# A change to a kernel

A Trainium2 kernel in raw Bass. Each change is traced through the code before it is run; then its result is given, and at the end why.

## The inputs

From the reference program:

~~~python
D_MODEL = 1024
BATCH = 1
SEQ = 256
DEPTH = 1
DEC_BATCH = 8
DEC_SEQ = 4
PAST_LEN = 2048
PAGE_SIZE = 128
LRU_WIDTH = D_MODEL
LRU_HEADS = 16
LRU_HEAD_DIM = LRU_WIDTH // LRU_HEADS
CONV_WIDTH = 4
LRU_C = 8.0
POOL_WIDTH = D_MODEL
POOL_WINDOWS = (2, 4, 8, 16)
POOL_GROUPS = len(POOL_WINDOWS)
POOL_GROUP_DIM = POOL_WIDTH // POOL_GROUPS
POOL_BUF = max(POOL_WINDOWS) - 1
N_EXPERTS = 32
TOP_K = 4
D_EXPERT = D_MODEL
SWIGLU_LIMIT = 7.0
SWIGLU_ALPHA = 1.702
PLE_DIM = 256
EPS = 1e-6
IN_COLS = LRU_WIDTH + POOL_WIDTH + 2 * D_MODEL
kernel_name = "hybrid_rglru_pool_moe_decode_step"
~~~

The reference program's inputs, by name, type and shape:

~~~text
x_prompt: float32 [1, 256, 1024]
x_sample: float32 [8, 4, 1024]
p_prompt: float32 [1, 1, 256, 256]
p_sample: float32 [1, 8, 4, 256]
state_lru_h: float32 [1, 8, 1024]
state_conv: float32 [1, 8, 3, 1024]
state_pool: float32 [1, 8, 15, 1024]
g_mix: float32 [1, 1024]
w_in: float32 [1, 1024, 4096]
conv_w: float32 [1, 4, 1024]
conv_b: float32 [1, 1024]
w_rg_a: float32 [1, 16, 64, 64]
b_rg_a: float32 [1, 1024]
w_rg_x: float32 [1, 16, 64, 64]
b_rg_x: float32 [1, 1024]
lru_lambda: float32 [1, 1024]
pool_w: float32 [1, 4, 256, 256]
pool_scale: float32 [1, 1024]
w_proj_a: float32 [1, 1024, 1024]
w_proj_b: float32 [1, 1024, 1024]
w_out: float32 [1, 1024, 1024]
g_moe: float32 [1, 1024]
w_router: float32 [1, 1024, 32]
b_router: float32 [1, 32]
w_gate_up: float32 [1, 32, 1024, 2048]
b_gate_up: float32 [1, 32, 2048]
w_down: float32 [1, 32, 1024, 1024]
b_down: float32 [1, 32, 1024]
g_ple: float32 [1, 1024]
w_ple_gate: float32 [1, 1024, 1024]
w_ple: float32 [1, 256, 1024]
g_ple_post: float32 [1, 1024]
g_final: float32 [1024]
~~~

## The kernel

This version passes the check below. Parts that the changes do not touch are left out, as marked.

~~~python
from contextlib import ExitStack
import concourse.bass as bass
from concourse import mybir
ALU = mybir.AluOpType
ACT = mybir.ActivationFunctionType
AX = mybir.AxisListType
F32 = mybir.dt.float32
BF16 = mybir.dt.bfloat16
I32 = mybir.dt.int32
U32 = mybir.dt.uint32
P = 128
D = 1024
KC = D // P
SEQ = 256
DB, DS = 8, 4
NTOK = SEQ + DB * DS
TT = 3
ROWS = [128, 128, 32]
TAIL = 48
CONV = 4
PB = 15
PG = 4
WIN = [2, 4, 8, 16]
HIST = DB * (PB + 1 + CONV - 1)
PLE = 256
EPS = 1e-6
NE = 32
TOPK = 4
CAP = 64
PASSES = -(-NTOK // CAP)
NCH = NE * PASSES
LIMIT, ALPHA = 7.0, 1.702
XA_W = (CONV - 1) + SEQ + DB * (CONV - 1 + DS)
# ... lines 34 to 40 stand in the diff
CHUNK_BANK = {"gate": 0, "hT": 0, "xT": 1, "up": 1, "x": 2, "out": 2}
B_S, B_Y = 3, [4, 5, 6]
PAIRS = NE // 2
GATE_LOADS, SMALL_LOADS = 4, 3
GU_PIECES, PIECES = KC // 2, KC // 2 + 2
BIAS_PARTS = 3
BIAS_ROWS = BIAS_PARTS * NE
V_GMIX, V_CW, V_CB, V_BRA, V_BRX, V_LAM, V_PS, V_GMOE, V_GPLE = 0, 8, 40, 48, 56, 64, 72, 80, 88
NVEC = 96
def front_pieces():
    uses, turn = [0] * SLOTS, {}
    for w, j, s in FRONT:
        turn[(w, j)] = (s, uses[s])
        uses[s] += 1
    return turn
# ... lines 56 to 63 stand in the diff
    def take(name, bank=None):
        if bank is None:
            bank = ring[at[0] % 4]
            at[0] += 1
        turns[name] = (bank, uses[bank])
        uses[bank] += 1
    for c in range(KC - 1):
        take(("uT", c), [0, 1, 2, 7, 3, 4, 5][c])
    take("vec0", 6)
    take("rstd", 6)
    take(("uT", KC - 1), 0)
    take("vec1", 6)
    at[0] = 1
# ... lines 77 to 91 stand in the diff
                take(("state", i, h))
        if w == "a":
            for t in range(TT):
                take(("pT", t))
        for c in range(KC):
            take((w, c))
    for t in range(TT):
        for half in range(2):
            take(("out", half, t))
        for h in range(2):
            if t:
                take(("xT", t - 1, h))
    take("logits")
    for h in range(2):
        take(("xT", TT - 1, h))
    take(("ple", 0, 0), 3)
    take(("ple", 0, 1), 4)
    take("rank")
    for i, name in enumerate([("ple", 2, 0), ("ple", 2, 1), ("ple", 1, 0), ("ple", 1, 1)]):
        take(name, 5 + i if i < 2 else 3 + i - 2)
    return turns, uses
def plan_tail():
    names = []
    for kind in ("x2T", "pg"):
        names += [(kind, t, h) for t in range(TT) for h in range(2)]
    return {name: (n % 8, n // 8) for n, name in enumerate(names)}
def chunk_turn(kind, n):
    turn = {"gate": 0, "hT": 1, "xT": 0, "up": 1, "x": -1, "out": 2}[kind]
    return CHUNK_BANK[kind], (max(0, 2 * n + turn) if isinstance(n, int) else n * 2 + turn)
# ... lines 121 to 124 left out
def hybrid_layer(nc, x_prompt, x_sample, p_prompt, p_sample, state_lru_h, state_conv, state_pool,
# ... lines 126 to 132 left out
    with ctx:
        def sb(name, shape, dt=F32):
            return ctx.enter_context(nc.sbuf_tensor(name, shape, dt))
        def sem(name):
            return ctx.enter_context(nc.semaphore(name))
        ps = ctx.enter_context(nc.psum_tensor("ps", [P, 8, 512], F32))
        ring = sb("ring", [P, SLOTS, KC, 512])
        x_tok = sb("x_tok", [P, TT, D])
        u_tok = sb("u_tok", [P, TT, D])
        work = sb("work", [P, 5, KC * NTOK])
        uT, ya, yb, ga, gb = (work[:, i, :].rearrange("p (c t) -> p c t", c=KC) for i in range(5))
        ident = sb("ident", [P, P])
        before = sb("before", [P, P], BF16)
# ... lines 146 to 148 left out
        gate_a = sb("gate_a", [P, KC, P])
# ... lines 150 to 158 left out
        hist_pool, hist_h, hist_conv = (hist[:, :, a:b] for a, b in
                                        ((0, DB * PB), (DB * PB, P), (P, HIST)))
        tail_a = sb("tail_a", [P, KC, TAIL])
        tail_b = sb("tail_b", [P, KC, TAIL])
        xa = sb("xa", [P, 2, 2 * XA_W])
        mixed = sb("mixed", [P, 2, NTOK])
        inv_count = sb("inv_count", [P, PB])
        stat = sb("stat", [P, 5, 4, TT])
        root_spare = sb("root_spare", [P, TT])
        sig_spare = sb("sig_spare", [P, TT])
        logits = sb("logits", [P, TT, NE])
# ... lines 170 to 173 left out
        chosen = sb("chosen", [P, TT, NE])
        member = sb("member", [P, TT, NE], BF16)
        comb = sb("comb", [P, TT, NE])
# ... lines 177 to 181 left out
        flat_u = u_tok[:].rearrange("p t d -> p (t d)")
        flat_x = x_tok[:].rearrange("p t d -> p (t d)")
        xc, r_, i_, a_ = (flat_u[:, k * 2 * XC_W:(k + 1) * 2 * XC_W].rearrange("p (c w) -> p c w", c=2)
                          for k in range(4))
        xb, s1, s2 = (flat_x[:, k * 2 * XB_W:(k + 1) * 2 * XB_W].rearrange("p (c w) -> p c w", c=2)
                      for k in range(3))
        raw_hist = work[:, 3, 0:D]
        raw_conv = work[:, 3, D:2 * D]
        raw_vec = work[:, 4, 0:P]
# ... lines 191 to 199 stand in the diff
        ple = flat_w[:, 5 * KC * NTOK - TT * D:5 * KC * NTOK].rearrange("p (t d) -> p t d", t=TT)
        g_post = gate_x[:].rearrange("p c w -> p (c w)")
# ... lines 202 to 209 stand in the diff
        up = flat_w[:, 1024:1536]
        sg = flat_w[:, 1536:2048]
        sel = flat_w[:, 2048:2048 + TT * CAP].rearrange("p (t s) -> p t s", s=CAP)
        hT = gate_a[:].rearrange("p c w -> p (c w)")[:, 0:KC * CAP].rearrange("p (c s) -> p c s", s=CAP)
        x_rows = gate_a[:].rearrange("p c w -> p (c w)")[:, 512:1024]
        used = poolw[:].rearrange("p a b c -> p (a b c)")
        o_pair = used[:, 0:D]
        sel_w = used[:, D:D + TT * P].rearrange("p (t s) -> p t s", t=TT)
        sel_wT = used[:, D + TT * P:D + 2 * TT * P].rearrange("p (t s) -> p t s", t=TT)
        old_hist = hist[:].rearrange("p c w -> p (c w)")
        onehot = old_hist[:, 0:TT * TOPK * NE].rearrange("p (t k e) -> p t k e", t=TT, k=TOPK)
        weighted = old_hist[:, 384:384 + TT * TOPK * NE].rearrange("p (t k e) -> p t k e", t=TT, k=TOPK)
# ... lines 222 to 227 left out
        landed = [sem(f"ring_landed{s}") for s in range(SLOTS)]
# ... lines 229 to 233 left out
        vec_landed = [sem(f"vec_landed{i}") for i in range(2)]
        hist_landed = sem("hist_landed")
        gates_landed = sem("gates_landed")
        small_landed = sem("small_landed")
# ... lines 238 to 245 stand in the diff
        decay_gated = sem("decay_gated")
        square_ready = sem("square_ready")
        mult_ready = sem("mult_ready")
        h_scanned = sem("h_scanned")
        ya_ready = sem("ya_ready")
        mixed_ready = sem("mixed_ready")
        merged_ready = sem("merged_ready")
        x_back = sem("x_back")
        state_stored = sem("state_stored")
# ... lines 255 to 263 left out
        bias_cast = sem("bias_cast")
        bias_rest = sem("bias_rest")
        bias_landed = sem("bias_landed")
# ... lines 267 to 284 left out
        roots = [sem(f"roots{g}") for g in range(5)]
        lam_set = sem("lam_set")
        stat_set = sem("stat_set")
# ... lines 288 to 290 left out
        def tok(t):
            return slice(t * P, t * P + ROWS[t])
# ... lines 293 to 295 left out
        def quarter(q):
            rows = ring[:, MOE_SLOT[q // 2], :, :].rearrange("p a b -> p (a b)").rearrange("p (k c) -> p k c", k=4)
# ... lines 298 to 300 left out
        def column_half(name):
            t, half = (name[2], name[1]) if name[0] == "out" else (name[1], name[2])
            at = ROWS[t] * half if t == TT - 1 else 0
            return slice(at, at + ROWS[t])
        def wait_filled(eng, name):
            bank, turn = turns[name]
            eng.wait_ge(filled[bank], turn + 1)
            return bank
# ... lines 309 to 332 left out
        class Chain:
# ... lines 334 to 341 left out
            def link(self, ins):
                self.need(self(ins))
        FRONT_IN = {"in": w_in[0], "a": w_proj_a[0], "b": w_proj_b[0], "out": w_out[0]}
# ... lines 345 to 347 left out
        def load_vectors(eng, part):
            for at, v in shares[part]:
                rows = v.rearrange("a (c p) -> (a c) p", p=P) if v is not conv_w \
                    else v.rearrange("a k (c p) -> (a k c) p", p=P)
                eng.dma_start(raw_vec[at:at + rows.shape[0], :], rows).then_inc(vec_landed[part], 16)
        block = ctx.enter_context(nc.Block())
        @block.sync
        def _(sp):
            def piece(dst_slot, src):
                return sp.dma_start(ring[:, dst_slot, :, :], src.rearrange("(k p) c -> p k c", p=P))
            def front_piece_used(w, j):
                bank, turn = turns[last_product(w, j)]
                sp.wait_ge(filled[bank], turn + 1)
            for t in range(2):
                sp.dma_start(x_tok[:, t, :], x_prompt[0, P * t:P * t + P, :]).then_inc(x_landed[t], 16)
            sp.dma_start(x_tok[0:32, 2, :], x_sample.rearrange("b t d -> (b t) d")).then_inc(x_landed[2], 16)
            def half_piece(k0):
                rows = FRONT_IN["in"][P * k0:P * k0 + 4 * P, 0:512].rearrange("(k p) c -> p k c", p=P)
                return sp.dma_start(ring[:, FRONT[0][2], k0:k0 + 4, :], rows)
# ... lines 367 to 379 stand in the diff
                    sp.dma_start(brouter[:], b_router[0:1, :].partition_broadcast(P)).then_inc(small_landed, 16)
                if s in holder:
                    front_piece_used(*holder[s])
                piece(s, FRONT_IN[w][:, 512 * j:512 * j + 512]).then_inc(landed[s], 16)
# ... lines 384 to 386 left out
            def piece_used(q, n):
                if q == GU_PIECES - 1 or q == PIECES - 1:
                    chunk_filled(sp, "up" if q < GU_PIECES else "out", n - 1)
                else:
                    sp.wait_ge(piece_used_up[q], n)
            def expert_piece(q, e):
                if q < GU_PIECES:
                    src = gu_rows[bass.ds(e * D + 2 * P * q, 2 * P), :].rearrange("(p k) c -> p (k c)", k=2)
                else:
                    src = dn_rows[bass.ds(e * D + 4 * P * (q - GU_PIECES), 4 * P), :] \
                        .rearrange("(p k) c -> p (k c)", k=4)
                sp.dma_start(whole_piece(q), src).then_inc(piece_landed[q], 16)
# ... lines 399 to 401 left out
            with sp.Fori(1, NE) as e:
# ... lines 403 to 405 left out
            sp.wait_ge(passes_ready, 1)
            passes = sp.value_load(passes_i[0:1, 0:1], min_val=1, max_val=PASSES)
            with sp.If(passes > 1):
                with sp.Fori(1, passes) as c:
                    with sp.Fori(0, NE) as e:
                        for q in range(PIECES):
                            piece_used(q, c * NE + e)
                            expert_piece(q, e)
            for q in range(4):
                piece_used(q // 2, passes * NE)
                sp.dma_start(quarter(q), w_ple_gate[0][256 * q:256 * q + 256, :]
                             .rearrange("(k p) c -> p k c", p=P)).then_inc(t_landed, 16)
            for t in range(TT):
                sp.wait_ge(y_ready, t + 1)
                dst = y_prompt[0, P * t:P * t + P, :] if t < 2 else y_sample.rearrange("b t d -> (b t) d")
                sp.dma_start(dst, y_tok[0:ROWS[t], t, :]).then_inc(y_stored, 16)
            sp.wait_ge(y_stored, 16 * TT)
        @block.gpsimd
        def _(pool):
            nc.gpsimd.memset(ident[:], 0.0).then_inc(pool_step, 1)
            nc.gpsimd.memset(before[:], 1.0).then_inc(pool_step, 1)
            pool.wait_ge(pool_step, 2)
            nc.gpsimd.affine_select(out=ident[:], in_=ident[:], compare_op=ALU.not_equal, fill=1.0, base=0,
                                    pattern=[[-1, P]], channel_multiplier=1).then_inc(consts_set, 1)
            nc.gpsimd.affine_select(out=before[:], in_=before[:], compare_op=ALU.is_gt, fill=0.0, base=0,
                                    pattern=[[1, P]], channel_multiplier=-1).then_inc(consts_set, 1)
            nc.gpsimd.memset(ones[:], 1.0).then_inc(consts_set, 1)
            nc.gpsimd.iota(iota_cap[:], pattern=[[1, CAP]], base=0, channel_multiplier=0,
                           allow_small_or_imprecise_dtypes=True).then_inc(consts_set, 1)
# ... lines 435 to 446 stand in the diff
            pool.dma_start(x_tok[0:32, 2, :], x_sample.rearrange("b t d -> (b t) d")).then_inc(x_back, 16)
            wait_filled(pool, ("gate", 3, 3))
            wait_filled(pool, ("pool", 3, 1))
            for t in range(2):
                pool.dma_start(p_tok[:, t, :], p_prompt[0, 0, P * t:P * t + P, :]).then_inc(p_landed, 16)
            pool.dma_start(p_tok[0:32, 2, :], p_sample[0].rearrange("b t d -> (b t) d")).then_inc(p_landed, 16)
            pool.dma_start(wple, w_ple[0].rearrange("(k p) c -> p k c", p=P)).then_inc(p_landed, 16)
# ... lines 454 to 459 stand in the diff
            stores = [
                (conv_prompt[0, 0], state_z[13:16, 0, :]),
                (pool_prompt[0, 0], state_z[1:16, 1, :]),
                (h_prompt[0], state_h[15:16, :]),
            ]
            for b in range(DB):
                at = 16 + DS * b
                stores += [(conv_sample[0, b], state_z[at + 1:at + DS, 0, :]),
                           (pool_sample[0, b, PB - DS:PB, :], state_z[at:at + DS, 1, :]),
                           (h_sample[0, b:b + 1, :], state_h[at + DS - 1:at + DS, :])]
# ... lines 470 to 479 stand in the diff
                .then_inc(g_last_landed, 16)
            pool.wait_ge(g_last_landed, 16)
            pool.wait_ge(g_post_landed, 16)
            pool.wait_ge(gain_landed, 16)
            pool.wait_ge(p_landed, 16 * 4)
        @block.tensor
        def _(pe):
# ... lines 487 to 491 left out
            def turn_block(bank, col, src, rows, width=P):
                return pe.transpose(ps[0:width, bank, col:col + rows], src, ident[0:rows, 0:rows])
            def product(name, pairs, out, ready=None):
                b = begin(name)
                for k, (lhs, rhs) in enumerate(pairs):
                    if ready is not None:
# ... lines 498 to 500 left out
            def wait_piece(w, j):
                s, turn = piece_turn[(w, j)]
                pe.wait_ge(landed[s], 16 * (turn + 1))
                return s
            def channel_block(name, s, c, rhs):
                col = (c % 4) * P
                if name == ("z", z_order()[0]):
                    b = begin(name)
                    for k in range(KC):
                        if k % 4 == 0:
                            pe.wait_ge(first_landed, 16) if k == 0 else pe.wait_ge(landed[s], 16)
# ... lines 512 to 518 left out
            def column_products(kind, t, rows, weights):
                names = [("out", h, t) if kind == "out" else (kind, t, h) for h in range(2)]
                if t < TT - 1:
                    for name, w in zip(names, weights):
                        product(name, list(zip(rows, w)), lambda b: ps[0:ROWS[t], b, :],
# ... lines 524 to 526 left out
                for k, row in enumerate(rows):
                    for name, w, b in zip(names, weights, banks):
                        mm = pe.matmul(ps[column_half(name), b, :], row, w[k], start=(k == 0),
                                       stop=(k == len(rows) - 1))
                        if k == len(rows) - 1:
                            mm.then_inc(filled[b], 1)
            pe.wait_ge(consts_set, 5)
# ... lines 534 to 538 left out
            for t in range(TT):
                pe.wait_ge(x_landed[t], 16)
                for c in range(KC - 1):
                    turn_input(c, t)
                if t == 1:
# ... lines 544 to 555 stand in the diff
                turn_input(KC - 1, t)
            def turn_histories():
                pe.wait_ge(hist_landed, 16 * 3)
                for i in range(3):
# ... lines 560 to 564 left out
            seen = {0}
            for n, c in enumerate(z_order()):
                s, _ = piece_turn[("in", c // 4)]
                if c // 4 not in seen:
# ... lines 569 to 581 stand in the diff
                    for i in range(2):
                        for q in range(2):
# ... lines 584 to 591 stand in the diff
                    for e in range(2):
                        product(("pool", g, e),
                                [(poolw[:, g, k, e * P:e * P + P], mixed[:, k, :]) for k in range(2)],
                                lambda b: ps[:, b, 0:NTOK])
            pe.wait_ge(ya_ready, PG)
# ... lines 597 to 603 left out
            turn_state(1, tail_b)
            wait_read(pe, ("pool", PG - 1, 0))
            wait_read(pe, ("pool", PG - 1, 1))
# ... lines 607 to 710 left out
            def weigh_down(n):
                b = CHUNK_BANK["out"]
                for j in range(2):
                    q = GU_PIECES + j
                    pe.wait_ge(piece_landed[q], n * 16 + 16)
                    for i in range(4):
                        at = D * i
# ... lines 718 to 730 left out
            pe.wait_ge(bias_cast, BIAS_PARTS)
# ... lines 732 to 773 left out
            for bank in B_Y:
                pe.wait_ge(emptied[bank], passes * NE + bank_uses[bank])
# ... lines 776 to 803 left out
        def _(act):
            step = Chain(act, act_step)
            load_vectors(act, 0)
            def square_sums(g, t, src, scratch):
                nc.scalar.activation(scratch[0:ROWS[t], :], src, ACT.Square,
                                     accum_out=stat[0:ROWS[t], g, 0, t:t + 1]).then_inc(squares[g], 1)
# ... lines 810 to 815 left out
            nc.scalar.activation(stat[:, 0, 2, :], stat[:, 0, 1, :], ACT.Sqrt).then_inc(roots[0], 1)
            b = wait_filled(act, "rstd")
            nc.scalar.copy(rstd_row, ps[:, b, 0:NTOK]).then_inc(emptied[b], 1)
# ... lines 819 to 831 left out
            def z_pool(p, i):
                c = 2 * p + i
                act.wait_ge(mixed_ready, p) if p else act.wait_ge(pads_set, 1)
                z_block(("z", 8 + c), xb[:, i, :], PB, hist_pool[:, c, :], tail_b[:, c, :])
            def lru_gates(p):
                if p:
                    act.wait_ge(h_scanned, p)
                for kind, dst, bias in ((0, r_, V_BRA), (1, i_, V_BRX)):
                    for i in range(2):
                        c = 2 * p + i
                        for q in range(2):
                            b = wait_filled(act, ("gate", p, 2 * i + q))
                            own = slice(64 * q, 64 * q + 64)
                            src = own if kind == 0 else slice(64 - 64 * q, 128 - 64 * q)
                            ins = nc.scalar.activation(dst[own, i, :], ps[src, b, 0:XC_W], ACT.Sigmoid,
                                                       bias=vec[own, bias + c:bias + c + 1])
# ... lines 848 to 861 left out
            def lru_mult(p):
                act.wait_ge(square_ready, p + 1)
                nc.scalar.activation(r_.rearrange("p c w -> p (c w)"), xa[:, p % 2, 0:2 * XC_W], ACT.Sqrt) \
                    .then_inc(mult_ready, 1)
            def lru_out(p):
                act.wait_ge(h_scanned, p + 1)
                for i in range(2):
                    nc.scalar.copy(ya[:, 2 * p + i, 0:SEQ], xc[:, i, 0:SEQ])
                    last = nc.scalar.copy(ya[:, 2 * p + i, SEQ:NTOK].rearrange("p (b t) -> p b t", b=DB),
                                          xc[:, i, SEQ:XC_W].rearrange("p (b w) -> p b w", b=DB)[:, :, CONV - 1:])
                last.then_inc(ya_ready, 1)
# ... lines 873 to 878 left out
            def z_gate(c):
                b = wait_filled(act, ("z", c))
                dst = ga[:, c - 16, :] if c < 24 else gb[:, c - 24, :]
                nc.scalar.activation(dst, ps[:, b, 0:NTOK], ACT.Sigmoid).then_inc(emptied[b], 1)
            for i in range(3):
                wait_read(act, ("hist", i))
            for p in range(4):
                z_lru(p, 0)
                if p:
                    lru_mult(p - 1)
                z_lru(p, 1)
                if p:
                    pool_out(p - 1)
# ... lines 892 to 904 stand in the diff
                    b = wait_filled(act, ("state", i, h))
                    dst = state_h[0:TAIL, 512 * h:512 * h + 512] if i == 2 else \
                        state_z[0:TAIL, i, 512 * h:512 * h + 512]
                    nc.scalar.copy(dst, ps[0:TAIL, b, :]).then_inc(emptied[b], 1)
            for t in range(TT):
                b = wait_filled(act, ("pT", t))
# ... lines 911 to 917 stand in the diff
                    act.wait_ge(bias_rest, i)
                nc.scalar.copy(bias_parts[0:rows, :], bias[0:rows, :]).then_inc(bias_cast, 1)
# ... lines 920 to 925 stand in the diff
                    .then_inc(roots[1], 1)
            for t in range(TT):
                act.wait_ge(top_ready, t + 1)
                nc.scalar.activation(wts[0:ROWS[t], t, 0:TOPK], top[0:ROWS[t], t, 0:TOPK], ACT.Exp,
                                     bias=wts[0:ROWS[t], t, 6:7],
# ... lines 931 to 949 left out
            nc.scalar.activation(stat[:, 2, 2, :], stat[:, 2, 1, :], ACT.Sqrt).then_inc(roots[2], 1)
# ... lines 951 to 955 left out
            with act.Fori(0, passes) as c:
                with act.Fori(0, PAIRS) as e2:
                    m = c * PAIRS + e2
                    for i in range(2):
                        n = m * 2 + i
                        chunk_read(act, "gate", n)
                        nc.scalar.activation(sg, gate, ACT.Sigmoid, scale=ALPHA).then_inc(sig_ready, 1)
# ... lines 963 to 968 left out
                        rows = o_pair[CAP * i:CAP * i + CAP, :]
                        nc.scalar.copy(rows[:, 0:512], ps[0:CAP, b, :])
                        nc.scalar.copy(rows[:, 512:1024], ps[CAP:2 * CAP, b, :]).then_inc(emptied[b], 1)
            for t in range(TT):
                for i in range(2 * TT):
                    if i // 2 == t:
                        bank, turn = pair_bank(i)
                        act.wait_ge(emptied[bank], passes * NE + (bank_uses[bank] + turn - 1))
# ... lines 977 to 980 left out
            nc.scalar.activation(stat[:, 3, 2, :], stat[:, 3, 1, :], ACT.Sqrt).then_inc(roots[3], 1)
            act.wait_ge(x2_squared, 1)
            for t in range(TT):
                R = ROWS[t]
                if t:
                    act.wait_ge(x3_ready, t)
                for half in range(2):
                    b = wait_tail_filled(act, ("pg", t, half))
                    nc.scalar.activation(sig[0:R, half, :], ps[column_half(("pg", t, half)), b, :], ACT.Sigmoid,
                                         scale=stat[0:R, 3, 3, t:t + 1]).then_inc(t_emptied[b], 1)
                nc.scalar.activation(root_spare[0:R, t:t + 1], stat[0:R, 3, 3, t:t + 1], ACT.Sqrt)
                act.wait_ge(x3_ready, t + 1)
                square_sums(4, t, x2[0:R, t, :], square_tail)
                act.wait_ge(means[4], t + 1)
                nc.scalar.activation(stat[0:R, 4, 2, t:t + 1], stat[0:R, 4, 1, t:t + 1], ACT.Sqrt) \
                    .then_inc(roots[4], 1)
                if t < TT - 1:
                    nc.scalar.activation(sig_spare[0:R, t:t + 1], stat[0:R, 3, 3, t:t + 1], ACT.Sigmoid)
        @block.vector
        def _(dve):
# ... lines 1001 to 1007 stand in the diff
                V.memset(inv_count[:, k:k + 1], 1.0 / (k + 1))
            step.link(V.memset(xa[:].rearrange("p b (c w) -> p (b c) w", c=2)[:, :, 0:CONV - 1], 0.0))
            def mean(g, rows, cols):
                V.tensor_scalar(stat[0:rows, g, 1, cols], stat[0:rows, g, 0, cols], 1.0 / D, EPS,
                                ALU.mult, ALU.add).then_inc(means[g], 1)
            dve.wait_ge(x_landed[1], 16)
            step.link(V.tensor_tensor(u_tok[:, 1, :], x_tok[:, 1, :], x_tok[:, 1, :], ALU.mult))
# ... lines 1015 to 1029 stand in the diff
                b = wait_filled(dve, ("uT", c))
                V.scalar_tensor_tensor(out=uT[:, c, :], in0=ps[:, b, 0:NTOK], scalar=vec[:, V_GMIX + c:V_GMIX + c + 1],
                                       in1=rstd_row, op0=ALU.mult, op1=ALU.mult).then_inc(emptied[b], 1)
            V.memset(xb[:, :, 0:PB], 0.0).then_inc(pads_set, 1)
# ... lines 1034 to 1036 left out
            for i in range(BIAS_PARTS):
                rows = slice(NE * i, NE * i + NE)
                V.tensor_copy(expert_col[rows, 0:NE], ident[rows, rows])
                V.tensor_copy(expert_col[rows, NE:NE + 1], ident[rows, NE * i:NE * i + 1])
# ... lines 1041 to 1047 left out
            step.link(V.tensor_scalar(L[0], lm, -1.0, None, ALU.mult))
            V.tensor_tensor(L[1], lm, L[0], ALU.max).then_inc(lam_abs, 1)
            step.link(V.tensor_scalar(L[3], L[0], 0.0, None, ALU.max))
            dve.wait_ge(lam_exp, 1)
            step.link(V.tensor_scalar(L[4], L[2], 2.0, None, ALU.add))
            step.link(V.reciprocal(L[5], L[4]))
            step.link(V.tensor_tensor(L[8], L[2], L[5], ALU.mult))
            step.link(V.tensor_tensor(L[9], L[8], L[8], ALU.mult))
            step.link(V.tensor_scalar(L[10], L[9], 1.0 / 17, None, ALU.mult))
            for m in range(15, 1, -2):
                step.link(V.scalar_tensor_tensor(out=L[10], in0=L[10], scalar=1.0 / m, in1=L[9], op0=ALU.add,
                                                 op1=ALU.mult))
            step.link(V.scalar_tensor_tensor(out=L[11], in0=L[10], scalar=1.0, in1=L[8], op0=ALU.add, op1=ALU.mult))
            step.link(V.scalar_tensor_tensor(out=L[11], in0=L[11], scalar=2.0, in1=L[3], op0=ALU.mult, op1=ALU.add))
            V.tensor_scalar(L[6], L[11], -8.0, None, ALU.mult)
            V.tensor_scalar(L[7], L[11], 8.0, None, ALU.mult).then_inc(lam_set, 1)
            def conv(p):
                for i in range(2):
                    wait_read(dve, ("z", 2 * p + i))
                if p:
                    dve.wait_ge(ya_ready, p)
                before_ = [0, 0]
                for k in range(CONV):
                    for i in range(2):
# ... lines 1072 to 1077 left out
                        else:
                            step.need(before_[i])
                            ins = V.scalar_tensor_tensor(out=xc[:, i, :], in0=src, scalar=w, in1=xc[:, i, :],
# ... lines 1081 to 1085 left out
            def pooling(g):
# ... lines 1087 to 1108 left out
                last.then_inc(mixed_ready, 1)
            def lru(p):
                dve.wait_ge(decay_ready, p + 1)
                sq = xa[:, p % 2, 0:2 * XC_W]
                flat = [t.rearrange("p c w -> p (c w)") for t in (a_, r_, i_, xc)]
                step.link(V.tensor_tensor(sq, flat[0], flat[0], ALU.mult))
                V.scalar_tensor_tensor(out=sq, in0=sq, scalar=1.0, in1=flat[1], op0=ALU.add, op1=ALU.mult) \
                    .then_inc(square_ready, 1)
                for i in range(4):
                    wait_read(dve, ("gate", p, i))
                step(V.tensor_tensor(flat[2], flat[2], flat[3], ALU.mult))
                step(V.memset(a_[:, :, SEQ:].rearrange("p c (b w) -> p c b w", b=DB)[:, :, :, CONV - 2:CONV - 1], 0.0))
                dve.wait_ge(mult_ready, p + 1)
                step(V.memset(xa[:, p % 2, :].rearrange("p (c w) -> p c w", c=2)[:, :, 0:CONV - 1], 0.0))
                step.link(V.memset(r_[:, :, 0:1], 1.0))
                step.link(V.tensor_tensor(flat[2], flat[2], flat[1], ALU.mult))
                step.link(V.tensor_copy(i_[:, :, SEQ:].rearrange("p c (b w) -> p c b w", b=DB)[:, :, :, CONV - 2],
                                        hist_h[:, 2 * p:2 * p + 2, :]))
                for i in range(2):
                    last = V.tensor_tensor_scan(out=xc[:, i, :], data0=a_[:, i, :], data1=i_[:, i, :], initial=0.0,
                                                op0=ALU.mult, op1=ALU.add)
# ... lines 1130 to 1134 left out
            dve.wait_ge(mixed_ready, PG)
            V.memset(x_tok[:, TT - 1, :], 0.0).then_inc(x_cleared, 1)
            for c in range(KC):
                b = wait_filled(dve, ("b", c))
                wait_read(dve, ("z", 24 + c))
                V.tensor_tensor(gb[:, c, :], gb[:, c, :], ps[:, b, 0:NTOK], ALU.mult).then_inc(emptied[b], 1)
            for c in range(KC):
                b = wait_filled(dve, ("a", c))
                wait_read(dve, ("z", 16 + c))
# ... lines 1144 to 1154 stand in the diff
                                       vec[:, at:at + 4].unsqueeze(2).to_broadcast([P, 4, ROWS[t]]), ALU.mult)
            def inverse_root(g, t):
                R = ROWS[t]
                dve.wait_ge(squares[g], t + 1)
                mean(g, R, slice(t, t + 1))
                dve.wait_ge(roots[g], t + 1)
                return V.reciprocal(stat[0:R, g, 3, t:t + 1], stat[0:R, g, 2, t:t + 1])
# ... lines 1162 to 1167 left out
            def channels_of(t):
                for h in range(2):
                    b = wait_filled(dve, ("xT", t, h))
                    turned(uT[:, 4 * h:4 * h + 4, tok(t)], b, t, V_GMOE + 4 * h).then_inc(emptied[b], 1)
            add_out(0)
            add_out(1)
            dve.wait_ge(state_stored, 16 * (4 + 3 * DB))
# ... lines 1175 to 1183 left out
            for t in range(TT):
                R = ROWS[t]
# ... lines 1186 to 1246 left out
            def gathered(n):
                b = chunk_filled(dve, "xT", n)
                V.tensor_tensor(in_halves(xg), by_channel(b), in_halves(xg_gain), ALU.mult).then_inc(emptied[b], 1)
# ... lines 1250 to 1254 left out
            dve.wait_ge(roots[2], 1)
            step.link(V.reciprocal(stat[:, 2, 3, :], stat[:, 2, 2, :]))
            for t in range(TT):
                R = ROWS[t]
# ... lines 1259 to 1265 left out
            with dve.Fori(0, passes) as c:
                with dve.Fori(0, PAIRS) as e2:
                    m = c * PAIRS + e2
                    for i in range(2):
# ... lines 1270 to 1283 left out
                        V.tensor_scalar(gate, ps[:, b, :], LIMIT, None, ALU.min).then_inc(emptied[b], 1)
                        dve.wait_ge(sig_ready, n + 1)
                        V.tensor_tensor(gate, gate, sg, ALU.mult).then_inc(swish_ready, 1)
# ... lines 1287 to 1296 left out
                    for i in range(2 * TT):
                        bank, turn = pair_bank(i)
                        dve.wait_ge(filled[bank], m * 2 + (bank_uses[bank] + turn + 1))
                        t, at = i // 2, 512 * (i % 2)
# ... lines 1301 to 1303 left out
            for t in range(TT):
                for h in range(2):
                    b = wait_tail_filled(dve, ("x2T", t, h))
                    turned(x2T[:, 4 * h:4 * h + 4, tok(t)], b, t, V_GPLE + 4 * h).then_inc(t_emptied[b], 1)
            dve.wait_ge(squares[3], TT)
            mean(3, P, slice(0, TT))
            dve.wait_ge(roots[3], 1)
            V.reciprocal(stat[:, 3, 3, :], stat[:, 3, 2, :]).then_inc(x2_squared, 1)
            dve.wait_ge(g_last_landed, 16)
            for t in range(TT):
                R = ROWS[t]
                for h in range(2):
# ... lines 1316 to 1319 left out
                    ins = V.tensor_tensor(x_half, x_half, s, ALU.add)
# ... lines 1321 to 1324 left out
                V.scalar_tensor_tensor(out=y_tok[0:R, t, :], in0=x2[0:R, t, :], scalar=stat[0:R, 4, 3, t:t + 1],
                                       in1=g_last[0:R, :], op0=ALU.mult, op1=ALU.mult).then_inc(y_ready, 1)
# ... lines 1327 to 1348 left out
~~~

## The check

Each version is built for the chip and then run in the instruction-level simulator with its race detector on. The run must end, and the outputs must be finite and agree with the reference within bounds. A version can fail by a data race, a semaphore race, a deadlock, NaN or inf, wrong values, a read of memory that it has not written, or a refusal by the build. The simulator fills memory that was never written with NaN and refuses most reads of bytes that still belong to an earlier tile.

## Change 1, to the kernel above

~~~diff
--- before.py
+++ after.py
@@ -34,7 +34,7 @@
 XC_W = XA_W - (CONV - 1)
 XB_W = PB + SEQ + DB * (PB + DS)
 SLOTS = 6
-FRONT = [("in", 0, 0), ("in", 2, 1), ("in", 1, 2), ("in", 3, 3), ("in", 4, 4), ("in", 5, 5),
+FRONT = [("in", 0, 0), ("in", 2, 1), ("in", 4, 2), ("in", 1, 3), ("in", 3, 4), ("in", 5, 5),
          ("in", 6, 0), ("in", 7, 1), ("b", 0, 2), ("b", 1, 3), ("a", 0, 4), ("a", 1, 5),
          ("out", 0, 0), ("out", 1, 1)]
 MOE_SLOT = [2, 3, 4, 5, 0, 1]
@@ -56,8 +56,12 @@
 def z_order():
     out = []
     for p in range(4):
-        out += [2 * p, 2 * p + 1, 8 + 2 * p, 9 + 2 * p]
-    return out + list(range(16, 32))
+        out += [2 * p, 2 * p + 1, 8 + 2 * p, 9 + 2 * p, 16 + 2 * p, 17 + 2 * p]
+    return out + list(range(24, 32))
+def gates_behind(n):
+    return n // 6 if n % 6 == 5 and n < 24 else None
+def pool_behind(n):
+    return n // 6 - 1 if n % 6 == 1 and 6 < n < 30 else None
 def plan_psum():
     turns, uses = {}, [0] * 8
     ring, at = [0, 1, 2, 7], [0]
@@ -77,15 +81,15 @@
     order = z_order()
     for n, c in enumerate(order):
         take(("z", c))
-        if n == 0:
+        if n == 1:
             for i in range(3):
                 take(("hist", i), 4 + i)
-        if n % 4 == 3 and n < 16:
+        if gates_behind(n) is not None:
             for i in range(4):
-                take(("gate", n // 4, i), 3 + i)
-        if n % 4 == 1 and 4 < n < 20:
+                take(("gate", gates_behind(n), i), 3 + i)
+        if pool_behind(n) is not None:
             for e in range(2):
-                take(("pool", n // 4 - 1, e))
+                take(("pool", pool_behind(n), e))
     for w, states in (("b", [0, 1]), ("a", [2])):
         for i in states:
             for h in range(2):
@@ -191,9 +195,9 @@
         flat_w = work[:].rearrange("p a b -> p (a b)")
         state_z = flat_w[:, 0:2 * D].rearrange("p (i d) -> p i d", i=2)
         at = KC * NTOK
-        bias = flat_w[:, at:at + 3 * D]
+        bias = flat_u[:, 0:3 * D]
         at += 3 * D
-        state_h = flat_w[:, at:at + D]
+        state_h = xa[:].rearrange("p a b -> p (a b)")[:, 0:D]
         bias_parts = flat_w[:, at:at + 3 * D // 2].bitcast(BF16)
         at += 3 * D // 2
         g_last = flat_w[:, at:at + D]
@@ -202,8 +206,7 @@
         p_tok = gate_a[:].rearrange("p c w -> p (c w)")[:, 0:TT * PLE].rearrange("p (t c) -> p t c", t=TT)
         wple = poolw[:].rearrange("p a b c -> p (a b c)").rearrange("p (k c) -> p k c", k=2)
         pT = mixed
-        rstd_row, rstd_diag = mixed[:, 0, :], mixed[:, 1, :]
-        ones_f = tail_b[:].rearrange("p c w -> p (c w)")[:, 0:P]
+        rstd_row = mixed[:, 0, :]
         square_row = xa[:].rearrange("p a b -> p (a b)")[:, 0:D]
         xg = flat_w[:, 0:KC * CAP].rearrange("p (c s) -> p c s", c=KC)
         gate = flat_w[:, 512:1024]
@@ -238,8 +241,7 @@
         consts_set = sem("consts_set")
         lam_abs = sem("lam_abs")
         lam_exp = sem("lam_exp")
-        ones_set = sem("ones_set")
-        diag_ready = sem("diag_ready")
+        rstd_ready = sem("rstd_ready")
         first_landed = sem("first_half_landed")
         xc_ready = sem("xc_ready")
         decay_ready = sem("decay_ready")
@@ -367,13 +369,14 @@
             half_piece(0).then_inc(first_landed, 16)
             half_piece(4).then_inc(landed[FRONT[0][2]], 16)
             holder = {FRONT[0][2]: FRONT[0][:2]}
-            for kind, w in enumerate((w_rg_a, w_rg_x)):
-                heads = w[0].rearrange("(c q) i j -> q i c j", q=2)
-                for q in range(2):
-                    at = 64 * (q ^ kind)
-                    sp.dma_start(gate_a[64 * q:64 * q + 64, :, at:at + 64], heads[q]).then_inc(gates_landed, 16)
             for w, j, s in FRONT[1:]:
                 if (w, j) == ("in", 1):
+                    for kind, wg in enumerate((w_rg_a, w_rg_x)):
+                        heads = wg[0].rearrange("(c q) i j -> q i c j", q=2)
+                        for q in range(2):
+                            at = 64 * (q ^ kind)
+                            sp.dma_start(gate_a[64 * q:64 * q + 64, :, at:at + 64], heads[q]) \
+                                .then_inc(gates_landed, 16)
                     sp.wait_ge(hist_landed, 16 * 3)
                     sp.dma_start(poolw[:], pool_w[0].rearrange("g (k p) c -> p g k c", p=P)).then_inc(small_landed, 16)
                     sp.dma_start(wrouter[:], w_router[0].rearrange("(k p) e -> p k e", p=P)).then_inc(small_landed, 16)
@@ -435,12 +438,13 @@
             nc.gpsimd.iota(iota_pass[:], pattern=[[CAP, PASSES]], base=0, channel_multiplier=0,
                            allow_small_or_imprecise_dtypes=True).then_inc(consts_set, 1)
             load_vectors(pool, 1)
+            pool.wait_ge(landed[FRONT[0][2]], 16)
             for dst, src in ((raw_hist[0:DB * PB, :], state_pool[0].rearrange("b t d -> (b t) d")),
                              (raw_hist[DB * PB:P, :], state_lru_h[0]),
                              (raw_conv[0:DB * (CONV - 1), :], state_conv[0].rearrange("b t d -> (b t) d"))):
                 pool.dma_start(dst, src).then_inc(hist_landed, 16)
+            pool.wait_ge(mixed_ready, PG)
             pool.dma_start(pool_sample[0, :, 0:PB - DS, :], state_pool[0, :, DS:PB, :]).then_inc(state_stored, 16)
-            pool.wait_ge(mixed_ready, PG)
             pool.wait_ge(x_cleared, 1)
             for t in range(2):
                 pool.dma_start(x_tok[:, t, :], x_prompt[0, P * t:P * t + P, :]).then_inc(x_back, 16)
@@ -454,6 +458,10 @@
             pool.dma_start(gain_pairs[:].rearrange("p (j k) -> p j k", k=2),
                            g_moe[0].rearrange("(j p k) -> p j k", p=P, k=2)).then_inc(gain_landed, 16)
             pool.dma_start(g_post, g_ple_post[0:1, :].partition_broadcast(P)).then_inc(g_post_landed, 16)
+            pool.wait_ge(ya_ready, PG)
+            for i in range(BIAS_PARTS):
+                pool.dma_start(bias[NE * i:NE * i + NE, 0:2 * D], b_gate_up[0]).then_inc(bias_landed, 16)
+                pool.dma_start(bias[NE * i:NE * i + NE, 2 * D:3 * D], b_down[0]).then_inc(bias_landed, 16)
             for i in range(3):
                 for h in range(2):
                     wait_read(pool, ("state", i, h))
@@ -470,10 +478,6 @@
             for dst, src in stores:
                 pool.dma_start(dst, src).then_inc(state_stored, 16)
             pool.wait_ge(state_stored, 16 * (len(stores) + 1))
-            wait_filled(pool, ("a", KC - 1))
-            for i in range(BIAS_PARTS):
-                pool.dma_start(bias[NE * i:NE * i + NE, 0:2 * D], b_gate_up[0]).then_inc(bias_landed, 16)
-                pool.dma_start(bias[NE * i:NE * i + NE, 2 * D:3 * D], b_down[0]).then_inc(bias_landed, 16)
             for half in range(2):
                 wait_filled(pool, ("out", half, TT - 1))
             pool.dma_start(g_last, g_final.rearrange("(a d) -> a d", a=1).partition_broadcast(P)) \
@@ -544,12 +548,11 @@
                     pe.wait_ge(vec_landed[0], 16 * len(shares[0]))
                     b = begin("vec0")
                     turn_block(b, 0, raw_vec[0:V_LAM, :], V_LAM).then_inc(filled[b], 1)
-            pe.wait_ge(ones_set, 1)
-            pe.wait_ge(diag_ready, TT)
+            pe.wait_ge(rstd_ready, 1)
             b = begin("rstd")
             for t in range(TT):
-                mm = pe.matmul(ps[:, b, t * P:t * P + ROWS[t]], ones_f[0:ROWS[t], :],
-                               rstd_diag[0:ROWS[t], tok(t)], start=True, stop=True)
+                mm = pe.matmul(ps[:, b, t * P:t * P + ROWS[t]], stat[0:ROWS[t], 0, 3, t:t + 1].to_broadcast([ROWS[t], P]),
+                               ident[0:ROWS[t], 0:ROWS[t]], start=True, stop=True)
             mm.then_inc(filled[b], 1)
             begin(("uT", KC - 1))
             for t in range(TT):
@@ -569,13 +572,13 @@
                     wait_piece("in", c // 4)
                     seen.add(c // 4)
                 channel_block(("z", c), s, c, uT)
-                if n == 0:
+                if n == 1:
                     pe.wait_ge(vec_landed[1], 16 * len(shares[1]))
                     b = begin("vec1")
                     turn_block(b, 0, raw_vec[0:NVEC, :], NVEC).then_inc(filled[b], 1)
                     turn_histories()
-                if n % 4 == 3 and n < 16:
-                    p = n // 4
+                p, g = gates_behind(n), pool_behind(n)
+                if p is not None:
                     if p == 0:
                         pe.wait_ge(gates_landed, 16 * GATE_LOADS)
                     pe.wait_ge(xc_ready, p + 1)
@@ -584,8 +587,7 @@
                             own = slice(64 * q, 64 * q + 64)
                             product(("gate", p, 2 * i + q), [(gate_a[own, 2 * p + i, :], xc[own, i, :])],
                                     lambda b: ps[:, b, 0:XC_W])
-                if n % 4 == 1 and 4 < n < 20:
-                    g = n // 4 - 1
+                if g is not None:
                     if g == 0:
                         pe.wait_ge(small_landed, 16 * SMALL_LOADS)
                     pe.wait_ge(mixed_ready, g + 1)
@@ -892,13 +894,15 @@
                     lru_out(p - 1)
                 z_pool(p, 0)
                 z_pool(p, 1)
+                z_gate(16 + 2 * p)
+                z_gate(17 + 2 * p)
                 lru_gates(p)
-            z_gate(16)
+            z_gate(24)
             lru_mult(3)
-            z_gate(17)
+            z_gate(25)
             pool_out(3)
             lru_out(3)
-            for c in range(18, 32):
+            for c in range(26, 32):
                 z_gate(c)
             for i in range(3):
                 for h in range(2):
@@ -911,7 +915,7 @@
                 nc.scalar.copy(pT[:, :, tok(t)], ps[:, b, 0:2 * P].rearrange("p (k t) -> p k t", k=2)[:, :, 0:ROWS[t]]) \
                     .then_inc(emptied[b], 1)
             act.wait_ge(bias_landed, 16 * 2 * BIAS_PARTS)
-            act.wait_ge(state_stored, 16 * (4 + 3 * DB))
+            wait_filled(act, ("b", KC - 1))
             for i in range(BIAS_PARTS):
                 rows = BIAS_ROWS - NE * i
                 if i:
@@ -920,6 +924,8 @@
             for t in range(TT):
                 for half in range(2):
                     wait_read(act, ("out", half, t))
+                if t == 0:
+                    act.wait_ge(bias_cast, BIAS_PARTS)
                 square_sums(1, t, x_tok[0:ROWS[t], t, :], u_tok[:, t, :])
                 act.wait_ge(means[1], t + 1)
                 nc.scalar.activation(stat[0:ROWS[t], 1, 2, t:t + 1], stat[0:ROWS[t], 1, 1, t:t + 1], ACT.Sqrt) \
@@ -1001,7 +1007,6 @@
             step = Chain(dve, dve_step)
             V = nc.vector
             V.memset(stat[:], 1.0).then_inc(stat_set, 1)
-            V.memset(ones_f, 1.0).then_inc(ones_set, 1)
             V.memset(topf[:], -1.0)
             V.memset(wts[:], 1.0)
             for k in range(PB):
@@ -1015,15 +1020,11 @@
             step.link(V.tensor_reduce(stat[:, 0, 0, 1:2], u_tok[:, 1, :], AX.X, ALU.add))
             dve.wait_ge(squares[0], TT - 1)
             mean(0, P, slice(0, TT))
-            dve.wait_ge(roots[0], 1)
-            step.link(V.reciprocal(stat[:, 0, 3, :], stat[:, 0, 2, :]))
-            dve.wait_ge(consts_set, 5)
-            for t in range(TT):
-                R = ROWS[t]
-                V.tensor_scalar(rstd_diag[0:R, tok(t)], ident[0:R, 0:R], stat[0:R, 0, 3, t:t + 1], None,
-                                ALU.mult).then_inc(diag_ready, 1)
             b = wait_filled(dve, "vec0")
             V.tensor_copy(vec[:, 0:V_LAM], ps[:, b, 0:V_LAM]).then_inc(emptied[b], 1)
+            dve.wait_ge(roots[0], 1)
+            V.reciprocal(stat[:, 0, 3, :], stat[:, 0, 2, :]).then_inc(rstd_ready, 1)
+            dve.wait_ge(consts_set, 5)
             wait_read(dve, "vec0")
             wait_read(dve, "rstd")
             for c in range(KC):
@@ -1144,11 +1145,12 @@
                 V.tensor_tensor(ga[:, c, :], ga[:, c, :], ps[:, b, 0:NTOK], ALU.mult).then_inc(emptied[b], 1)
                 wait_read(dve, ("a", c))
                 V.tensor_tensor(ga[:, c, :], ga[:, c, :], gb[:, c, :], ALU.add).then_inc(merged_ready, 1)
-            for i in range(1, BIAS_PARTS):
-                rows = BIAS_ROWS - NE * i
-                dve.wait_ge(bias_cast, i)
-                V.tensor_tensor(bias[0:rows, :], bias[0:rows, :], bias_parts[0:rows, :], ALU.subtract) \
-                    .then_inc(bias_rest, 1)
+                if c in (1, 3):
+                    i = (c + 1) // 2
+                    rows = BIAS_ROWS - NE * i
+                    dve.wait_ge(bias_cast, i)
+                    V.tensor_tensor(bias[0:rows, :], bias[0:rows, :], bias_parts[0:rows, :], ALU.subtract) \
+                        .then_inc(bias_rest, 1)
             dve.wait_ge(x_back, 16 * TT)
             def turned(dst, bank, t, at):
                 return V.tensor_tensor(dst, ps[:, bank, :].rearrange("p (c t) -> p c t", c=4)[:, :, 0:ROWS[t]],
~~~

### Trace

1. The hunks, in the diff's order:
   - `FRONT`: in4 moves to slot 2, in1 to slot 3, in3 to slot 4.
   - `z_order`: six z blocks per group; `gates_behind` and `pool_behind` are new.
   - `plan_psum`: hist banks 4 to 6 are taken at n == 1; gate and pool turns use the helpers.
   - `bias` moves to `flat_u`, `state_h` to `xa`; `rstd_diag` and `ones_f` go.
   - Semaphores: `ones_set` and `diag_ready` become `rstd_ready`.
   - SP: the gate loads move behind in4.
   - Pool: a wait on `landed[0]` before the histories; `mixed_ready` wait moved up; bias loads moved up behind `ya_ready`; the `("a", KC - 1)` wait goes.
   - PE: rstd by a broadcast `stat` column against `ident`; vec1 and histories at n == 1; helpers for gates and pools.
   - ACT: two `z_gate` calls per group; bias cast waits for `("b", KC - 1)` in place of `state_stored`; a `bias_cast` wait before `square_sums(1, ...)`.
   - DVE: `ones_f` memset and diagonal removed, vec0 copy before the reciprocal, bias subtraction inside the `a` loop.

2. Plan against issue order. `z_order` begins 0, 1, 8, 9, 16, 17, 2, 3 and ends 24 to 31. `gates_behind` gives 0, 1, 2, 3 at n = 5, 11, 17, 23. `pool_behind` gives 0, 1, 2, 3 at n = 7, 13, 19, 25; n = 1 fails `6 < n`. PE calls the same helpers, gates before pools, as the plan does; no n has both. ACT reads z 2p, 2p+1, pool p-1, z 8+2p, 9+2p, 16+2p, 17+2p, gates p; the tail is `z_gate(24)`, `z_gate(25)`, `pool_out(3)`, which matches the pool at n = 25. The orders agree.

3. Does the ring stall? The ring starts at index 1, so z0, z1, z8, z9 take banks 1, 2, 7, 0, and z16, z17 take 1, 2 again. These need ACT to empty z0 and z1. ACT first waits for the histories to be read; PE issues those after n = 1, before it needs z0 emptied at n = 4. Bank 6 runs vec0, rstd, vec1, hist 2, the order PE issues. Pool 0 takes banks 1 and 2 after z16 and z17, which `z_gate` empties before `lru_gates(0)`. No cycle appears.

4. Weight slots. The first group needs pieces 0, 2, 4, in slots 0, 1, 2, all issued before SP reaches `if (w, j) == ("in", 1)`. There SP waits `hist_landed` 48, which Pool supplies after `landed[0]` reaches 16, from `half_piece(4)` issued earlier. Can in6 in slot 0 also meet that Pool wait? in6 comes after SP's `hist_landed` wait, and those loads come after Pool's wait, so no. PE needs `gates_landed` 64 only at n = 5; the loads precede SP's wait. b0 reuses slot 2 behind in4's last product; the body of `last_product` is left out.

5. The rstd product. `stat[0:R, 0, 3, t:t+1].to_broadcast([R, 128])` is the stationary operand, K = R, M = 128, in SBUF, with a free step of 0 and dim 0 still stepping rows. Against `ident` each output row m, column n is stat[n]: 128 + 128 + 32 = 288 columns in one bank. The operands are fp32, and N is at most 128. The Trainium skill, SBUF, asks that partitions come from dim 0 and that later dims be element steps, which holds. `ident` is covered by PE's `consts_set` 5, the column by `rstd_ready`. DVE now copies vec0 before its roots wait; PE fills vec0 at t == 1, ahead of rstd, and `mean` already ran, so ACT's root does not depend on that copy.

6. Early gates and the raw histories. `raw_hist` and `raw_conv` lie in `work[:, 3]`, which is `ga`. `z_gate(16)` writes `ga[:, 0, :]` from the first group, much earlier than before. Does it overwrite history not yet transposed? PE transposes at n = 1, and ACT passes `wait_read(act, ("hist", i))` before any group; the read of each bank follows PE's fill. `raw_vec` in `gb` meets `z_gate(24)` only at n = 24, long after vec1. Closed.

7. `bias` in `u_tok`. XA_W = 3 + 256 + 56 = 315 and XC_W = 312, so xc, r_, i_, a_ fill 4 * 624 = 2496 of the 3072 columns. Pool writes after `ya_ready` 4, which `lru_out(3)` raises after its copies of xc and after `h_scanned` 4. That scan follows `mult_ready` (ACT's last write of r_) and the linked reads of i_ and a_. PE's gate reads are covered by `wait_filled(pool, ("gate", 3, 3))`. ACT's squares later use `u_tok` as scratch; `act.wait_ge(bias_cast, BIAS_PARTS)` closes this, since the third cast waits for `bias_rest` 2, DVE's last access.

8. `bias_parts` stays at 2304 + 3072 = 5376 to 6912. `yb` is 4608 to 6912, read by the b products; `wait_filled(act, ("b", KC - 1))` orders the cast behind them, as matmuls complete in program order by the Trainium skill on TensorE. `state_h` formerly began at 5376, which is why the old cast waited for `state_stored`; it is now elsewhere. `state_z` is in uT, written again by `channels_of` after DVE's own `state_stored` wait.

9. `state_h` in `xa`: 1024 of 1260 columns, rows 0 to 47 written by ACT. The last DVE touch of `xa` is the pad memset of p = 3, ahead of the linked memset of r_ and the scan; ACT passes `h_scanned` 4 in `lru_out(3)`. The printed later aliases of `xa` are only `square_row`.

10. Deadlock in the bias exchange. At c = 1 DVE waits `bias_cast` 1. ACT reaches cast 0 after z gates, states, pT, `bias_landed` 96 and b7. PE issues b products, states and pT before a0; DVE's b loop is done. Pool reaches the loads after `x_cleared`, raised before DVE's loops, and `ya_ready`. At c = 3, i = 2 needs `bias_cast` 2, behind `bias_rest` 1. `out` products are not needed by ACT before the casts. No cycle.

11. The removed `("a", KC - 1)` wait also stood before `g_last`, which lies at 6912 in `ga`; the wait for both `("out", half, TT - 1)` still precedes that load. The total of `state_stored` remains 16 * 28 = 448.

12. No fault follows from the printed lines. The riskiest new access is the bias load into `u_tok` over the LRU tiles, closed by `pool.wait_ge(ya_ready, PG)`. Next come the early gate writes over the raw histories, closed by `wait_read(act, ("hist", i))`. The left-out users of xc and `xa` leave some doubt; the forecast is a pass.

Verdict before the run: it passes the check (chance of passing: 82 in 100).

### Result

The version passed the check. It also gave the right result on a Trainium2 chip.

## Why change 1 passed

A near version failed with a data race:

~~~text
RaceCondition: Single-core race (core 0)
WRITE(u_tok) without proper synchronization with prior op READ(u_tok) which is Activation instruction #179, but this WRITE is only synchronized with Activation instructions through #178.
Prior Instruction I-1842 : ACT TensorCopy wait:S[bias_rest]>=2 out=[dt.bfloat16@work_set+10752:[[23040, 32], [1, 3072]]] in=[dt.float32@u_tok_set:[[3072, 32], [1, 3072]]]  update:S[bias_cast]++1
[cut]
~~~

From that version to this one:

~~~diff
--- before.py
+++ after.py
@@ -925,4 +925,6 @@
                 for half in range(2):
                     wait_read(act, ("out", half, t))
+                if t == 0:
+                    act.wait_ge(bias_cast, BIAS_PARTS)
                 square_sums(1, t, x_tok[0:ROWS[t], t, :], u_tok[:, t, :])
                 act.wait_ge(means[1], t + 1)
~~~

The change moves `bias` to `flat_u[:, 0:3 * D]`, all 3072 columns of `u_tok`. ACT reads it in the casts, `nc.scalar.copy(bias_parts[0:rows, :], bias[0:rows, :])`, and soon after uses `u_tok[:, t, :]` as the scratch output of `square_sums(1, t, ...)`. That is where it could most easily have broken.

The line that holds it is `act.wait_ge(bias_cast, BIAS_PARTS)` at t == 0. `bias_cast` rises once per cast, so 3 means that all three reads have finished. The third cast itself waits for `bias_rest` 2, so DVE's subtractions in `bias` are finished too.

The near version lacks only these two lines. Its message names a READ of `u_tok` by an ACT TensorCopy that waits for `bias_rest` >= 2 and increments `bias_cast`: the third cast, on 32 partitions and 3072 columns. The later WRITE(u_tok) is synchronized with Activation only through #178, one short of #179. The message does not print the writer; likely it is the first square's scratch.

The deciding rule follows from the message and from the two lines that mend it: between two compute instructions on ACT, as here the cast and the square, program order alone does not order the later one's scratch write behind the earlier one's read. In the kernel before the change, `bias` lay in `work`, so the squares did not touch what the casts read.

The trace in hindsight. The forecast was right. Step 7 decided it: it names `act.wait_ge(bias_cast, BIAS_PARTS)` as what closes the squares' scratch over `bias`, the very line that the near version lacks. Step 12 ranks another access, the bias load over the LRU tiles, as the riskiest; the near run shows the scratch write was one that needed its line.

The numbers recount: 4 * 624 = 2496, `bias_parts` columns 5376 to 6912, 16 * 28 = 448, and `bias_landed` 96.

Step 4 rests on the left-out body of `last_product`, and steps 7 and 9 on partly left-out users of xc and `xa`. The simulator pass settles these doubts for the simulator; on the chip the result was right.

To carry over. When a buffer moves onto memory that the same engine later uses as scratch, check that a wait or an explicit drain puts the engine behind the completion of its own last read there before the first scratch write.
